# A change to a kernel

A Trainium2 kernel in raw Bass. Each change is traced through the code before it is run; then its result is given, and at the end why.

## The inputs

From the reference program:

~~~python
D_MODEL = 1024
BATCH = 1
SEQ = 1024
DEPTH = 1
HEAD_DIM = 64
SB_HEADS = 8
SB_WIDTH = SB_HEADS * HEAD_DIM
CONV_GROUPS = 4
CONV_WIDTH_CH = CONV_GROUPS * HEAD_DIM
MEM_HEADS = 4
MEM_WIDTH = MEM_HEADS * HEAD_DIM
MIX_WIDTH = SB_WIDTH + CONV_WIDTH_CH + MEM_WIDTH
N_MEM = 256
CONV_K = 3
SB_BLOCK = 128
EPS = 1e-6
SPLIT_POINTS = [
    SB_WIDTH,
    2 * SB_WIDTH,
    3 * SB_WIDTH,
    3 * SB_WIDTH + CONV_WIDTH_CH,
    3 * SB_WIDTH + 2 * CONV_WIDTH_CH,
    3 * SB_WIDTH + 3 * CONV_WIDTH_CH,
    3 * SB_WIDTH + 3 * CONV_WIDTH_CH + MEM_WIDTH,
]
PROJ_WIDTH = 3 * SB_WIDTH + 3 * CONV_WIDTH_CH + MEM_WIDTH + MIX_WIDTH
_first_inputs = first_inputs
_narrow_inputs = first_inputs
GRID_W = 64
CTX_LEN = 256
N_Q_HEADS = 8
N_KV_HEADS = 2
Q_GROUP = N_Q_HEADS // N_KV_HEADS
ATT_Q_W = N_Q_HEADS * HEAD_DIM
ATT_KV_W = N_KV_HEADS * HEAD_DIM
Q_BLOCK = 128
ROPE_THETA = 10000.0
ROPE_AXIS_DIM = HEAD_DIM // 2
HY_W = D_MODEL // 4
HY_ORDER = 2
HY_SHORT = 3
def setup_inputs(seed=0):
    out = dict(first_inputs(seed))
    for name, value in second_inputs(seed + 1).items():
        if name != "x":
            out[name + "_2"] = value
    for name, value in third_inputs(seed + 2).items():
        if name != "x":
            out[name + "_3"] = value
    return out
def setup_inputs(seed=0):
    import zlib
    import numpy as np
    out = dict(_drawn_inputs(seed))
    spreads = {}
    factors = {'ctx_2': 8.0,
     'c_ctx_2': 4.371,
     'norm1_g_2': 7.047,
     'norm2_g_2': 7.163,
     'q_gain_2': 8.0,
     'k_gain_2': 8.0,
     'hy_short_b_2': 8.0,
     'hy_f_b1_2': 7.163,
     'hy_f_b2_2': 6.294,
     'hy_f_freq_2': 8.0}
    for name, (base, spread) in spreads.items():
        noise = np.random.default_rng([zlib.crc32(name.encode()), seed]).standard_normal(out[name].shape)
        drawn = base * np.exp(spread * noise) if base else spread * noise
        out[name] = jnp.asarray(drawn.astype(out[name].dtype))
    for name, factor in factors.items():
        out[name] = (out[name] * factor).astype(out[name].dtype)
    return out
~~~

## The kernel

This version passes the check below. Parts that the changes do not touch are left out, as marked.

~~~python
from contextlib import ExitStack
import numpy as np
import concourse.bass as bass
from concourse import mybir
from concourse.bass import ds
F32 = mybir.dt.float32
I32 = mybir.dt.int32
U32 = mybir.dt.uint32
ALU = mybir.AluOpType
ACT = mybir.ActivationFunctionType
AX = mybir.AxisListType
P = 128
T = 1024
HALF = 512
D = 1024
KD = D // P
# ... lines 17 to 32 left out
    def sb(self, name, shape, dt=F32):
        return self.ctx.enter_context(self.nc.sbuf_tensor(f"{self.name}_{name}", shape, dt))
    def ps(self, name, shape):
        return self.ctx.enter_context(self.nc.psum_tensor(f"{self.name}_{name}", shape, F32))
    def sem(self, name):
        self.sems.append(self.nc.alloc_semaphore(f"{self.name}_{name}"))
        return self.sems[-1]
    def block(self):
        return self.ctx.enter_context(self.nc.Block())
# ... lines 42 to 48 left out
def gemm_phase(nc, name, acts, w_dram, K, w_col0, n_cols, tokens=T, act_dram=None, out_dram=None, out_row0=0,
# ... lines 50 to 60 left out
    with Phase(nc, name) as ph:
# ... lines 62 to 74 left out
        copied = [ph.sem(f"copied{s}") for s in range(2)]
        gained, pool_step, out_free = ph.sem("gained"), ph.sem("pool_step"), [ph.sem(f"out_free{s}") for s in range(2)]
        w_view = w_dram.rearrange("(c p) n -> p c n", p=P)
        block = ph.block()
# ... lines 79 to 167 left out
        def _(act):
            def copy_out(i, s, m=P):
                act.wait_ge(out_free[s], i * 16 + 16)
                for h, (t0, tn) in enumerate(halves):
# ... lines 172 to 176 left out
                    else:
                        nc.scalar.activation(out_sb[s][0:m, t0:t0 + tn], acc[s][h][0:m, 0:tn], ACT.Copy).then_inc(copied[s], 1)
                if out_dram is not None:
                    act.wait_ge(copied[s], i * NH + 2 * NH)
                    act.dma_start(out_dram[ds((i * 2 + s) * P + out_row0, m), :], out_sb[s][0:m, :]).then_inc(out_free[s], 16)
            for s in range(2):
                act.sem_inc(copied[s], NH)
# ... lines 184 to 193 left out
def transpose_phase(nc, name, ident, src_dram, dst, tokens):
    KC = src_dram.shape[1] // P
    NB = KC // 4
    pairs = tokens // P // 2
    with Phase(nc, name) as ph:
        rows = [ph.sb(f"rows{s}", [P, KC * P]) for s in range(2)]
        turned = [[ph.ps(f"turned{s}{b}", [P, 4, P]) for b in range(NB)] for s in range(2)]
        rows_loaded = [ph.sem(f"rows_loaded{s}") for s in range(2)]
        turned_ready = [ph.sem(f"turned_ready{s}") for s in range(2)]
        copied = [ph.sem(f"copied{s}") for s in range(2)]
        block = ph.block()
        @block.sync
        def _(sp):
            def load(i, s):
                sp.dma_start(rows[s][:, :], src_dram[ds((i * 2 + s) * P, P), :]).then_inc(rows_loaded[s], 16)
            for s in range(2):
                load(0, s)
            if pairs > 1:
                with sp.Fori(1, pairs) as i:
                    for s in range(2):
                        sp.wait_ge(turned_ready[s], i * NB)
                        load(i, s)
        @block.tensor
        def _(pe):
            with pe.Fori(0, pairs) as i:
                for s in range(2):
                    pe.wait_ge(rows_loaded[s], i * 16 + 16)
                    pe.wait_ge(copied[s], i * NB + NB)
                    for b in range(NB):
                        for c in range(4):
                            tr = nc.tensor.transpose(turned[s][b][:, c, :], rows[s][:, (4 * b + c) * P:(4 * b + c + 1) * P],
                                                     ident[:, :])
                        tr.then_inc(turned_ready[s], 1)
        @block.vector
        def _(dve):
            for s in range(2):
                dve.sem_inc(copied[s], NB)
            with dve.Fori(0, pairs) as i:
                for s in range(2):
                    for b in range(NB):
# ... lines 234 to 239 stand in the diff
    KC = len(chunks)
    SQUARES = 4
    halves = [(h, min(HALF, tokens - h)) for h in range(0, tokens, HALF)]
    with Phase(nc, name) as ph:
# ... lines 244 to 248 left out
        src_loaded = [ph.sem(f"src_loaded{c}") for c in range(KC if src_dram is not None else 0)]
# ... lines 250 to 253 left out
        block = ph.block()
# ... lines 255 to 257 left out
        def _(sp):
            if src_dram is not None:
                for c in range(KC):
                    sp.dma_start(src[:, c, :], src_dram[c]).then_inc(src_loaded[c], 16)
# ... lines 262 to 271 left out
            if store_dram is not None:
                done = len(halves) * KC
                sp.wait_ge(shifted if shift_cols is not None else scaled, done)
                for c in range(KC):
                    sp.dma_start(store_dram[c], dst[:, c, :]).then_inc(stored, 16)
                sp.wait_ge(stored, 16 * KC)
        @block.scalar
        def _(act):
            act.preload_act_table_set("natural_log_exp_and_others")
            n = m = 0
            def squares(k):
# ... lines 283 to 285 left out
                for c in groups[g][0]:
                    if src_dram is not None and h == 0:
# ... lines 288 to 292 left out
            def shift(k):
# ... lines 294 to 296 left out
                for c in groups[g][0]:
                    act.wait_ge(scaled, m + 1)
                    nc.scalar.activation(dst[:, c, t0:t0 + tn], dst[:, c, t0:t0 + tn], ACT.Identity,
                                         bias=shift_cols[:, c:c + 1]).then_inc(shifted, 1)
# ... lines 301 to 317 left out
        def _(pe):
            n = 0
            for k, (h, g) in enumerate(steps):
                t0, tn = halves[h]
                if k >= 2:
                    pe.wait_ge(mean_ready, k - 1)
                for j, c in enumerate(groups[g][0]):
                    pe.wait_ge(square_ready, n + 1)
                    nc.tensor.matmul(sums[k % 2][:, 0:tn], sum_matrix[:, :], square[n % SQUARES][:, 0:tn], start=(j == 0),
                                     stop=(j == len(groups[g][0]) - 1)).then_inc(square_used, 1)
                    n += 1
# ... lines 329 to 362 left out
def norm_gemm_phase(nc, name, ones, src, w_dram, n_cols, g_vec, out_dram, scale_cols=None, shift_cols=None, final_g=None,
# ... lines 364 to 371 left out
    double = final_g is not None
# ... lines 373 to 404 left out
        copied, out_free = [ph.sem(f"copied{s}") for s in range(2)], [ph.sem(f"out_free{s}") for s in range(2)]
        gate_sig = [ph.sem(f"gate_sig{s}") for s in range(2)]
        w_view = w_dram.rearrange("(c p) n -> p c n", p=P)
        block = ph.block()
# ... lines 409 to 502 left out
            def sum_squares(h):
                for p in range(KC // 2):
                    for w in range(WAYS):
                        pe.wait_ge(pair_ready, pair_count(h, p, w))
                        nc.tensor.matmul(sums[w][h][:, :], ones[:, :], pair[w][p][:, :], start=(p == 0),
                                         stop=(p == KC // 2 - 1)).then_inc(pair_used, 1)
# ... lines 509 to 660 left out
def late_norm_gemm_phase(nc, name, ones, src, w_dram, n_cols, g_vec, out_dram, final_g=None, gate_pair=None, gate_shift=0):
# ... lines 662 to 668 left out
    double = final_g is not None
    rest_col = gate_pair * 2 * P if gate_shift else n_cols // P * P
    WAYS = 2 if double else 1
    with Phase(nc, name) as ph:
# ... lines 673 to 696 left out
        copied, out_free = [ph.sem(f"copied{s}") for s in range(2)], [ph.sem(f"out_free{s}") for s in range(2)]
        gate_sig, gated_ready = [ph.sem(f"gate_sig{s}") for s in range(2)], [ph.sem(f"gated_ready{s}") for s in range(2)]
        w_view = w_dram.rearrange("(c p) n -> p c n", p=P)
        block = ph.block()
# ... lines 701 to 725 left out
        def _(act):
# ... lines 727 to 735 left out
            def inverse(h):
# ... lines 737 to 739 left out
                if double:
                    nc.scalar.activation(first_inv[h][:, :], log_sum[0][h][:, :], ACT.Exp, scale=-1.0).then_inc(factor_ready, 1)
                    act.wait_ge(sum_scaled, h + 1)
                    nc.scalar.activation(log_sum[1][h][:, :], log_sum[1][h][:, :], ACT.Ln, scale=1.0 / D,
                                         bias=eps[:, 0:1]).then_inc(log_ready, 1)
# ... lines 745 to 754 left out
            def gate_and_store(i, s):
                for h in range(NH):
                    act.wait_ge(copied[s], i * NH + (NH + h + 1))
# ... lines 758 to 760 left out
            for s in range(2):
                act.sem_inc(copied[s], NH)
# ... lines 763 to 788 left out
        def _(pe):
            def sum_squares(h):
                for p in range(KC // 2):
                    for w in range(WAYS):
                        pe.wait_ge(pair_ready, pair_count(h, p, w))
                        nc.tensor.matmul(sums[w][h][:, :], ones[:, :], pair[w][p][:, :], start=(p == 0),
                                         stop=(p == KC // 2 - 1)).then_inc(pair_used, 1)
# ... lines 796 to 802 left out
            def tile(i, s, m=P):
                pe.wait_ge(w_split[s], i + 1)
                pe.wait_ge(copied[s], i * NH + NH)
# ... lines 806 to 808 left out
            half_tile(0, 0, 0, arriving=True)
            pe.wait_ge(w_split[1], 1)
# ... lines 811 to 818 stand in the diff
            for i, s, m in rest:
                tile(i, s, m)
        @block.vector
        def _(dve):
# ... lines 823 to 846 left out
            def scale_out(i, s, m=P):
                dve.wait_ge(out_free[s], i * 16 + 16)
                for h in range(NH):
                    dve.wait_ge(acc_ready[s], i * NH + (h + 1))
                    tt(out_sb[s][0:m, at(h)], acc[s][h][0:m, :], inv[h][0:m, :], ALU.mult).then_inc(copied[s], 1)
# ... lines 852 to 858 left out
            if double:
# ... lines 860 to 917 left out
def latent_attend_phase(nc, name, ident, causal, n_heads, q_rows, qr_rows, k_rows, kr_rows, v_rows, out_rows, scale, xT, x_spill):
    NQ = T // P
    NU = n_heads * NQ
    PROBS, STATS, AHEAD = 4, 4, 2
# ... lines 922 to 943 left out
        turned = [ph.ps(f"turned{b}", [P, 4, P]) for b in range(2)]
# ... lines 945 to 950 left out
        turned_ready, turned_copied, o_ready, o_copied = (ph.sem("turned_ready"), ph.sem("turned_copied"), ph.sem("o_ready"),
                                                          ph.sem("o_copied"))
        stored = [ph.sem(f"stored{b}") for b in range(2)]
        x_spilled = ph.sem("x_spilled")
        block = ph.block()
# ... lines 956 to 1135 left out
def head_attend_phase(nc, name, ident, ones, n_heads, per_kv, q_rows, k_rows, v_rows, out_rows, nk, scale, prefetch=()):
    NQ, NB = T // P, nk // P
    NT, NKV = n_heads * NQ, n_heads // per_kv
    NV = NKV // 2
    TURNS = [(b, min(4, NB - b)) for b in range(0, NB, 4)]
    NG = len(TURNS)
# ... lines 1142 to 1144 left out
    STATS, PROBS = 4, 3
# ... lines 1146 to 1165 left out
        turned = [ph.ps(f"turned{b}", [P, 4, P]) for b in range(2)]
# ... lines 1167 to 1176 left out
        turned_ready, hi_ready, lo_ready = ph.sem("turned_ready"), ph.sem("hi_ready"), ph.sem("lo_ready")
# ... lines 1178 to 1180 left out
        block = ph.block()
# ... lines 1182 to 1443 left out
def stick_phase(nc, name, ident, neg_future, qT, kT, vT, out_rows, n_heads):
    NQ = T // P
# ... lines 1446 to 1472 left out
        turned = [ph.ps(f"turned{b}", [P, 4, P]) for b in range(2)]
# ... lines 1474 to 1479 left out
        turned_ready, turned_copied, o_ready, o_copied = (ph.sem("turned_ready"), ph.sem("turned_copied"), ph.sem("o_ready"),
                                                          ph.sem("o_copied"))
        stored = [ph.sem(f"stored{b}") for b in range(2)]
        block = ph.block()
# ... lines 1484 to 1660 left out
        block = ph.block()
        @block.sync
        def _(sp):
            for dst, src in pairs:
                sp.dma_start(dst, src).then_inc(loaded, 16)
            sp.wait_ge(loaded, 16 * len(pairs))
MOD_STEPS = (4, 4, 4)
def modulation_rows(nc, acc, w, silu, cs):
    for c in cs:
        mm = nc.tensor.matmul(acc, silu[:, :, c], w[:, c, :], start=(c == 0), stop=(c == KD - 1))
    return mm
def turn_rows(nc, out, rows, ident):
    for b in range(rows.shape[1] // P):
        tr = nc.tensor.matmul(out[:, b, :], rows[:, b * P:(b + 1) * P], ident[0:2, 0:2], start=True, stop=True)
# ... lines 1675 to 1677 left out
    NB, RING = b_mod.shape[1] // P, 3
# ... lines 1679 to 1681 left out
        before, after, acc = ([ph.sb(f"{n}{s}", [P, T]) for s in range(2)] for n in ("before", "after", "acc"))
        vec_rows, sig = ph.sb("vec_rows", [NB + 2 * KD, P]), ph.sb("sig", [P, 2 * KD])
        w = [ph.sb(f"w{s}", [P, KD, HALF]) for s in range(RING)]
        turned = ph.ps("turned", [P, NB + 2 * KD])
        rows = [ph.sb(f"rows{s}", [2, HALF]) for s in range(2)]
        made = [ph.ps(f"made{s}", [2, HALF]) for s in range(2)]
# ... lines 1688 to 1691 left out
        step_done, made_ready, rows_ready, turned_ready, cols_ready = (ph.sem("step_done"), ph.sem("made_ready"), ph.sem("rows_ready"),
                                                                       ph.sem("turned_ready"), ph.sem("cols_ready"))
        block = ph.block()
# ... lines 1695 to 1733 left out
        def _(act):
            act.wait_ge(vec_turned, 1)
            nc.scalar.activation(sig[:, :], turned[:, NB:], ACT.Sigmoid).then_inc(sig_ready, 1)
# ... lines 1737 to 1772 left out
def query_key_phase(nc, name, ident, block_ones, rot, src_rows, q_gain, k_gain, cos_d, sin_d, dst_rows, copies, w_mod, silu, bias, cols, first, n_steps):
    NQ = len(src_rows)
# ... lines 1775 to 1779 left out
    with Phase(nc, name) as ph:
# ... lines 1781 to 1786 left out
        rows = [ph.sb(f"rows{s}", [2, HALF]) for s in range(2)]
        made = [ph.ps(f"made{s}", [2, HALF]) for s in range(2)]
        made_cols = ph.ps("made_cols", [P, 4 * n_steps, 2])
        x_loaded, w_loaded = [ph.sem(f"x_loaded{n}") for n in range(NQ)], [ph.sem(f"w_loaded{s}") for s in range(RING)]
        gains_loaded, tables_loaded, copied, stored = ph.sem("gains_loaded"), ph.sem("tables_loaded"), ph.sem("copied"), ph.sem("stored")
# ... lines 1792 to 1795 left out
        made_ready, rows_ready, turned_ready, cols_ready = ph.sem("made_ready"), ph.sem("rows_ready"), ph.sem("turned_ready"), ph.sem("cols_ready")
        block = ph.block()
# ... lines 1798 to 1849 left out
        def _(pe):
            def modulation(todo):
                for n, c in todo:
                    if c == 0:
                        pe.wait_ge(w_loaded[n % RING], 16 * (n // RING + 1))
                        if n >= 2:
                            pe.wait_ge(rows_ready, n - 1)
                    mm = modulation_rows(nc, made[n % 2][:, :], w[n % RING], silu, [c])
                    if c == KD - 1:
                        mm.then_inc(made_ready, 1)
# ... lines 1860 to 1932 left out
        block = ph.block()
        @block.tensor
        def _(pe):
            for j, (n, c, h) in enumerate(steps):
                if j >= 2:
                    pe.wait_ge(parts_ready, 2 * (j - 1))
                nc.tensor.matmul(moved[j % 2][:, :], rot[:, :], src[:, c, h * HALF:(h + 1) * HALF], start=True,
                                 stop=True).then_inc(moved_ready, 1)
        @block.vector
        def _(dve):
            for j, (n, c, h) in enumerate(steps):
                t = slice(h * HALF, (h + 1) * HALF)
                if j >= 2:
                    dve.wait_ge(out_ready, j - 1)
                nc.vector.tensor_tensor(cos_part[j % 2][:, :], src[:, c, t], cos[:, t], ALU.mult).then_inc(parts_ready, 1)
                dve.wait_ge(moved_ready, j + 1)
                nc.vector.tensor_tensor(sin_part[j % 2][:, :], moved[j % 2][:, :], sin[:, t], ALU.mult).then_inc(parts_ready, 1)
                dve.wait_ge(parts_ready, 2 * (j + 1))
                nc.vector.tensor_tensor(out[n][:, t], cos_part[j % 2][:, :], sin_part[j % 2][:, :], ALU.add).then_inc(out_ready, 1)
        @block.sync
        def _(sp):
            for n in range(len(chunks)):
                sp.wait_ge(out_ready, 2 * n + 2)
                rows = dst_rows[n]
                sp.dma_start(rows, out[n][0:rows.shape[0], :]).then_inc(stored, 16)
            sp.wait_ge(stored, 16 * len(chunks))
# ... lines 1959 to 1962 left out
    for _ in range(2):
# ... lines 1964 to 1980 left out
def hyena_filter_phase(nc, name, ident, ones, featsT, w1, b1, w2, b2, w3, freq, decay, bias, rows, taps_w, taps_b, short, tables, table_hi,
                       table_lo, delta, gain, gain_cols, xT, x_spill, w_mod, silu, mod_bias, cols, first):
    F, E = w1.shape[1], w1.shape[0]
    NT, NC, NJ = T // P, rows.shape[0] // P, 8
# ... lines 1985 to 1987 left out
    n_steps, w_view = MOD_STEPS[2], w_mod.rearrange("(c p) n -> p c n", p=P)
    conv_at = {1: 2, 3: 3, 5: 4, 6: 5}
    with Phase(nc, name) as ph:
# ... lines 1991 to 1999 left out
        taps, bias_sb = ph.sb("taps", [P, NC, 3]), ph.sb("bias", [P, NC])
        line = [ph.sb(f"line{s}", [P, T + 2]) for s in range(2)]
        acc = [ph.sb(f"acc{s}", [P, T]) for s in range(2)]
        total = ph.sb("total", [P, W])
        mod_w = [ph.sb(f"mod_w{s}", [P, KD, HALF // 2]) for s in range(2)]
        mod_rows = ph.sb("mod_rows", [2, n_steps * HALF])
        made = ph.ps("made", [2, 2 * P])
        mod_loaded, mod_used, cols_made = [ph.sem(f"mod_loaded{s}") for s in range(2)], ph.sem("mod_used"), ph.sem("cols_made")
        rows_made, rows_turned = ph.sem("rows_made"), ph.sem("rows_turned")
        norm = ph.ps("norm", [P, W])
        pre = [ph.ps(f"pre{h}", [P, W]) for h in range(2)]
# ... lines 2011 to 2016 left out
        coef_loaded, padded, bias_loaded, spilled = ph.sem("coef_loaded"), ph.sem("padded"), ph.sem("bias_loaded"), ph.sem("spilled")
        line_loaded, line_first, line_step = [ph.sem(f"line_loaded{s}") for s in range(2)], ph.sem("line_first"), ph.sem("line_step")
# ... lines 2019 to 2024 stand in the diff
            def load_line(c):
# ... lines 2026 to 2035 left out
            def load_mod(n):
                if n >= 2:
                    sp.wait_ge(mod_used, n - 1)
                c0 = first * HALF + n * 2 * P
                sp.dma_start(mod_w[n % 2][:, :, :], w_view[:, :, c0:c0 + 2 * P]).then_inc(mod_loaded[n % 2], 16)
# ... lines 2041 to 2045 left out
            for dst, src in ((feats[:, :], featsT), (w1_sb[:, :], w1), (w2_sb[:, :], w2), (w3_sb[:, :], w3)):
                sp.dma_start(dst, src).then_inc(loaded, 16)
# ... lines 2048 to 2050 left out
                sp.dma_start(taps[:, :, i], taps_w[i].rearrange("(c p) -> p c", p=P),
                             allow_slow_non_contiguous=True).then_inc(coef_loaded, 16)
# ... lines 2053 to 2071 stand in the diff
            for i in range(2, NT):
                load_decay(i)
                if i + 3 < 2 * n_steps:
                    load_mod(i + 3)
# ... lines 2076 to 2084 left out
                sp.wait_ge(line_stored[s], 16 * (NC // 2))
        @block.tensor
# ... lines 2087 to 2103 stand in the diff
                for d in range(2):
                    mm = nc.tensor.matmul(norm[:, :], ones[:, :], size[i % 2][:, d, :], start=(i == 0 and d == 0),
                                          stop=(i == NT - 1 and d == 1))
                mm.then_inc(summed, 1)
            for i in range(NT):
# ... lines 2109 to 2112 left out
                    mm = nc.tensor.matmul(taps_ps[i % 2][:, d, :], hidden[1][:, e + 2 * u * P:2 * (u + 1) * P:2], w3_sb[:, d * W:(d + 1) * W],
                                          start=True, stop=True)
# ... lines 2115 to 2121 stand in the diff
            turn_rows(nc, pre[1][:, 0:8 * n_steps].rearrange("p (b r) -> p b r", r=2), mod_rows, ident).then_inc(rows_turned, 1)
            pe.wait_ge(gain_ready, 1)
            for c in range(2):
                tr = nc.tensor.transpose(pre[0][:, c * P:(c + 1) * P], gain[:, 256 + c * P:256 + (c + 1) * P], ident[:, :])
            tr.then_inc(gain_turned, 1)
        @block.vector
        def _(dve):
            def conv(c):
                s = c % 2
                for n in (1, 2):
                    if n == 1:
                        dve.wait_ge(line_first, c + 1)
                    else:
                        dve.wait_ge(line_step, c + 1)
# ... lines 2136 to 2144 stand in the diff
            dve.wait_ge(loaded, 16 * 7)
            count = 0
            for layer in range(2):
                for h in range(2):
                    dve.wait_ge(pre_ready, 2 * layer + h + 1)
                    nc.vector.tensor_scalar(hidden[layer][:, h * W:(h + 1) * W], pre[h][0:F, :], consts[:, layer:layer + 1],
                                            consts[:, 2:3], ALU.add, ALU.mult).then_inc(done, 1)
# ... lines 2152 to 2163 stand in the diff
                dve.wait_ge(decay_loaded[i % 2], 16 * (i // 2 + 1))
                if i >= 2:
# ... lines 2166 to 2175 left out
                nc.vector.tensor_tensor(region(e, 0)[:, u, :], filt[i % 2][:, 0, :], filt[i % 2][:, 1, :], ALU.add).then_inc(pair_ready, 1)
                nc.vector.tensor_tensor(region(e, 1)[:, u, :], filt[i % 2][:, 0, :], filt[i % 2][:, 1, :],
# ... lines 2178 to 2185 stand in the diff
            dve.wait_ge(bias_loaded, 16)
            nc.vector.tensor_tensor(delta[:, :], delta[:, :], norm[:, :], ALU.mult).then_inc(delta_ready, 1)
# ... lines 2188 to 2191 left out
            nc.vector.tensor_copy(gain_cols[:, :], pre[0][:, 0:2 * P:P]).then_inc(cols_ready, 1)
            dve.wait_ge(cols_ready, 1)
            dve.wait_ge(rows_turned, 1)
            nc.vector.tensor_tensor(cols[:, 4 * first:4 * (first + n_steps), :], pre[1][:, 0:8 * n_steps].rearrange("p (b r) -> p b r", r=2),
                                    mod_bias[:, 4 * first:4 * (first + n_steps)].rearrange("p (b o) -> p b o", o=1).to_broadcast([P, 4 * n_steps, 2]),
# ... lines 2197 to 2199 left out
        def _(act):
            steps = 7
            def high(j):
                n, b = j // 2, 2 * (j % 2)
                act.wait_ge(raw_loaded[j % 4], 16 * (j // 4 + 1))
                nc.scalar.activation(table_hi[n][:, b:b + 2, :], raw[j % 4][:, :, :], ACT.Copy).then_inc(raw_hi, 1)
            def first_tap(c):
# ... lines 2207 to 2213 left out
                nc.scalar.activation(acc[s][:, :], line[s][:, 0:T], ACT.Identity, scale=taps[:, c, 0:1],
                                     bias=bias_sb[:, c:c + 1]).then_inc(line_first, 1)
# ... lines 2216 to 2228 stand in the diff
                    first_tap(conv_at[i])
                act.wait_ge(filt_ready, i + 1)
# ... lines 2231 to 2236 stand in the diff
                n, b = j // 2, 2 * (j % 2)
                pool.wait_ge(raw_hi, j + 1)
                nc.gpsimd.tensor_tensor(table_lo[n][:, b:b + 2, :], raw[j % 4][:, :, :], table_hi[n][:, b:b + 2, :].bitcast(F32),
                                        ALU.subtract).then_inc(raw_lo, 1)
            pool.wait_ge(raw_lo, NJ)
def hyena_spectrum_phase(nc, name, ident, short, tables, table_hi, table_lo, delta, gain, gain_cols, xT, x_spill, hy):
    W, C, NU = HALF, 256, 4
    CO, SO, CE, SE = range(4)
    region = lambda e, kind: xT[:, 2 * (2 * kind + e):2 * (2 * kind + e) + 2, :].rearrange("p a (b n) -> p (a b) n", n=W)
    H = xT[:, :, :].rearrange("p (r a) (b n) -> p r (a b) n", r=4, n=W)
    stages = [(1, 0, CO), (1, 1, SO), (0, 0, CE), (0, 1, SE)]
    NM = 8
    with Phase(nc, name) as ph:
# ... lines 2250 to 2272 left out
        block = ph.block()
        @block.sync
        def _(sp):
# ... lines 2276 to 2288 left out
            for half in range(2):
                sp.wait_ge(y_ready, 2 * (6 + 2 * half))
                sp.dma_start(xT[:, half:KD:2, :], x_spill[:, half:KD:2, :]).then_inc(x_back, 16)
# ... lines 2292 to 2298 left out
        def _(pe):
            def turn(src, ready):
                for b in range(4):
                    for n in range(2):
                        t0 = b // 2 + 2 * (2 * (b % 2) + n) * P
                        for c in range(2):
                            tr = nc.tensor.transpose(back_ps[b][:, n * C + c * P:n * C + (c + 1) * P],
# ... lines 2306 to 2454 left out
        def _(pool):
            for n in range(2):
                for k in range(NU):
                    pool.wait_ge(back_hi_ready, NU * n + k + 1)
                    nc.gpsimd.tensor_tensor(back_lo[n][:, k, :], work[:, k, :], back_hi[n][:, k, :].bitcast(F32),
                                            ALU.subtract).then_inc(back_ready, 1)
# ... lines 2461 to 2555 left out
    NJ, RING = len(chunks), 4
# ... lines 2557 to 2572 left out
        block = ph.block()
# ... lines 2574 to 2663 left out
        def _(pool):
            for j in range(NJ):
                pool.wait_ge(tab_hi_ready, j + 1)
                nc.gpsimd.tensor_tensor(tab_lo[j % 3][:, 1, :], raw[j % RING][:, 1, :], tab_hi[j % 3][:, 1, :].bitcast(F32),
                                        ALU.subtract).then_inc(sin_lo_ready, 1)
# ... lines 2669 to 2672 left out
    for rows in branches:
# ... lines 2674 to 2698 left out
        block = ph.block()
# ... lines 2700 to 2893 left out
def mix_phase(nc, name, ones, y, gate, gate_rows, groups, gains, w_dram, xT):
    HC, NT, W = 4, KD, HALF
# ... lines 2896 to 2898 left out
    NP, NG = KD // 2, len(groups)
# ... lines 2900 to 2916 left out
        block = ph.block()
# ... lines 2918 to 2920 left out
        def _(sp):
            def load_w(n):
                if n >= 2:
                    sp.wait_ge(w_lo_ready, n - 1)
                sp.dma_start(w_raw[n % 2][:, :, :], w_dram[:, n * P:(n + 1) * P].rearrange("(c p) m -> p c m", p=P)).then_inc(w_loaded[n % 2], 16)
            load_w(0)
            load_w(1)
            for c in range(0, KD, 2):
                load_columns(sp, gain[:, c:c + 2], gains[c // 2], gain_loaded)
            for n in range(2, NT):
                load_w(n)
            for c in range(KD):
                sp.wait_ge(acts_ready, c + 1)
                sp.dma_start(gate[:, c, :], gate_rows(c)[:, at(1)]).then_inc(gate_loaded[c], 16)
        @block.tensor
        def _(pe):
            def sum_squares(h, p):
                x = NP * h + p
                g = group_of[2 * p]
                pe.wait_ge(pair_ready, x + 1)
                if h and p == pairs_to[g] - pairs_of[g]:
                    pe.wait_ge(log_ready, g + 1)
                nc.tensor.matmul(sums[g][:, :], ones[:, :], square[2 * (p % 2)][:, :], start=(p == pairs_to[g] - pairs_of[g]),
                                 stop=(p == pairs_to[g] - 1)).then_inc(pair_summed, 1)
# ... lines 2945 to 2986 left out
            def high(h, c):
                x = KD * h + c
                act.wait_ge(scaled, x + 1)
                if h and c < HC:
                    act.wait_ge(first_half_done, 2)
                elif h:
                    act.wait_ge(acc_ready, NT)
                nc.scalar.activation(acts_hi[:, c, :], gate[:, c, :], ACT.Copy).then_inc(acts_hi_ready, 1)
# ... lines 2995 to 3085 left out
        def _(pool):
            for n in range(NT):
                pool.wait_ge(w_hi_ready, n + 1)
                nc.gpsimd.tensor_tensor(w_lo[n][:, :, :], w_raw[n % 2][:, :, :], w_hi[n][:, :, :].bitcast(F32), ALU.subtract).then_inc(w_lo_ready, 1)
def route_phase(nc, name, ident, iota_row, iota_col, hT, w_sb, w_loaded, h_dram, token_of_slot, weight_of_slot, xT, x_spill):
    NT, E = T // P, N_EXPERTS
# ... lines 3092 to 3100 left out
        turned = [ph.ps(f"turned{b}", [P, 4, P]) for b in range(2)]
# ... lines 3102 to 3117 left out
        turned_ready, turned_copied, x_stored = ph.sem("turned_ready"), ph.sem("turned_copied"), ph.sem("x_stored")
        block = ph.block()
        @block.sync
        def _(sp):
            sp.dma_start(x_spill, xT[:, :, :]).then_inc(x_stored, 16)
            for t in range(NT):
                sp.wait_ge(turned_copied, 2 * t + 2)
                sp.dma_start(h_dram[t * P:(t + 1) * P, :], h_rows[t % 2][:, :]).then_inc(stored[t % 2], 16)
            for b in range(2):
                sp.wait_ge(stored[b], 16 * (NT // 2))
            sp.wait_ge(x_stored, 16)
# ... lines 3129 to 3233 left out
def expert_phase(nc, name, ident, h_dram, token_of_slot, weight_of_slot, w_gate, w_up, w_down, sums_dram, xT, x_spill):
    E, NT = N_EXPERTS, T // P
    NF = FF // HALF
    NJ = NF // 2
# ... lines 3238 to 3244 left out
        rows = ph.sb("rows", [P, D])
# ... lines 3246 to 3253 left out
        turned, x_turned = ph.ps("turned", [P, 4, P]), ph.ps("x_turned", [P, 4, P])
# ... lines 3255 to 3263 left out
        turned_ready, act_hi_ready, actT_ready = ph.sem("turned_ready"), ph.sem("act_hi_ready"), ph.sem("actT_ready")
        y_ready = ph.sem("y_ready")
        block = ph.block()
# ... lines 3267 to 3492 left out
    NT = T // P
    with Phase(nc, name) as ph:
        rows = [ph.sb(f"rows{s}", [P, D]) for s in range(2)]
        turned = [[ph.ps(f"turned{s}{b}", [P, 4, P]) for b in range(2)] for s in range(2)]
        loaded = [ph.sem(f"loaded{s}") for s in range(2)]
        turned_ready, added = ph.sem("turned_ready"), ph.sem("added")
        block = ph.block()
        @block.sync
        def _(sp):
            for t in range(NT):
                if t >= 2:
                    sp.wait_ge(turned_ready, 2 * (t - 1))
                sp.dma_start(rows[t % 2][:, :], src_dram[t * P:(t + 1) * P, :]).then_inc(loaded[t % 2], 16)
        @block.tensor
        def _(pe):
            for t in range(NT):
                pe.wait_ge(loaded[t % 2], 16 * (t // 2 + 1))
                if t >= 2:
                    pe.wait_ge(added, KD * (t - 1))
                for b in range(2):
                    for j in range(4):
                        f = 4 * b + j
                        tr = nc.tensor.transpose(turned[t % 2][b][:, j, :], rows[t % 2][:, f * P:(f + 1) * P], ident[:, :])
                    tr.then_inc(turned_ready, 1)
        @block.vector
        def _(dve):
            for t in range(NT):
                for f in range(KD):
                    dve.wait_ge(turned_ready, 2 * t + f // 4 + 1)
                    out = x[:, f, t * P:(t + 1) * P]
                    nc.vector.scalar_tensor_tensor(out=out, in0=turned[t % 2][f // 4][:, f % 4, :], scalar=gain[:, f:f + 1],
                                                   in1=out, op0=ALU.mult, op1=ALU.add).then_inc(added, 1)
def latent_phase(nc, name, ones, rot, lat_rows, kr_rows, q_gain, kv_gain, w_uq, w_ukv, positions, freq_col, uq, ukv, qr, kr):
    H, QW = MLA_HEADS, NOPE + ROPE
# ... lines 3527 to 3544 left out
        rope, turned = ([ph.sb(f"{n}{i}", [P, T]) for i in range(3)] for n in ("rope", "turned"))
# ... lines 3546 to 3559 left out
        acc_ready, copied = ph.sem("acc_ready"), ph.sem("copied")
        stored = [ph.sem(f"stored{s}") for s in range(RING)]
        angle_step, tables_ready = ph.sem("angle_step"), ph.sem("tables_ready")
        moved_ready, cos_ready, sin_ready, turned_ready, turned_stored = (ph.sem("moved_ready"), ph.sem("cos_ready"), ph.sem("sin_ready"),
                                                                          ph.sem("turned_ready"), ph.sem("turned_stored"))
        block = ph.block()
# ... lines 3566 to 3616 left out
            def high(u):
                g, h = units[u]
                for c in groups[g][0]:
                    act.wait_ge(scaled, chunks_of.index((c, h)) + 1)
                    nc.scalar.activation(acts_hi[:, c, at(h)], lat[:, c, at(h)], ACT.Copy).then_inc(hi_ready, 1)
# ... lines 3622 to 3662 left out
            def sum_squares(u):
                g, h = units[u]
                if u >= 2:
                    pe.wait_ge(log_ready, u - 1)
                for j, c in enumerate(groups[g][0]):
                    n = chunks_of.index((c, h))
                    pe.wait_ge(square_ready, n + 1)
                    nc.tensor.matmul(sums[u % 2][:, :], ones[:, :], square[n % 4][:, :], start=(j == 0),
                                     stop=(j == len(groups[g][0]) - 1)).then_inc(square_used, 1)
# ... lines 3672 to 3755 left out
RC = RW // P
# ... lines 3757 to 3771 left out
        bias, cols, mix = ph.sb("bias", [P, 2, RC]), ph.sb("cols", [P, 3, RC]), ph.sb("mix", [P, 3 * RC + 1])
# ... lines 3773 to 3790 left out
        block = ph.block()
# ... lines 3792 to 3995 left out
    after = (row < col).astype(np.float32)
# ... lines 3997 to 4027 left out
        block = ph.block()
# ... lines 4029 to 4077 left out
        def _(pool):
            for tile in be_bd + bd:
                nc.gpsimd.memset(tile, 0.0).then_inc(zeroed, 1)
# ... lines 4081 to 4218 left out
        turned = [ph.ps(f"turned{b}", [P, NP, P]) for b in range(2)]
# ... lines 4220 to 4225 left out
        block = ph.block()
# ... lines 4227 to 4250 left out
        def _(pool):
            for s in range(2):
                nc.gpsimd.memset(ux_bd[s][:, :, :], 0.0).then_inc(ux_zeroed, 1)
# ... lines 4254 to 4303 left out
        def _(act):
            act.wait_ge(ux_zeroed, 2)
            for c in range(NCH):
                act.wait_ge(ux_ready, c + 1)
                if c >= 2:
                    act.wait_ge(sy_ready, c - 1)
                src = ux_ps[c % 2][:, :, :, :].rearrange("p q a n -> p (q a) n")
                for h in range(2):
                    r = slice(64 * h, 64 * h + 64)
                    copy = nc.scalar.activation(ux_bd[c % 2][r, :, r], src[r, :, :], ACT.Copy)
                copy.then_inc(ux_copied, 1)
# ... lines 4315 to 4360 left out
def last_phase(nc, name, ident, ones, block_ones, mix_rows, wkv_rows, gate_rows, bonus, ln_g, ln_b, w_dram, post_g, xT, x_spill, out_dram, ahead):
    HC, NT, W = 4, KD, HALF
    with Phase(nc, name) as ph:
# ... lines 4364 to 4374 left out
        rows = [ahead[:, 8 + b, :] for b in range(4)] + [ahead[:, 4 + b, :] for b in range(4)]
        log_col, inv_col = ph.sb("log_col", [P, 8]), ph.sb("inv_col", [P, 8])
        acc = [ph.ps(f"acc{j}", [P, W]) for j in range(4)]
        turned = [ph.ps(f"turned{b}", [P, 4, P]) for b in range(3)]
# ... lines 4379 to 4395 left out
        block = ph.block()
# ... lines 4397 to 4620 left out
        def _(dve):
# ... lines 4622 to 4634 left out
            def norm(h, r):
# ... lines 4636 to 4692 left out
            for r in range(HC):
                center(1, r)
                if r >= 2:
                    norm(1, r - 2)
            norm(1, 2)
            norm(1, 3)
# ... lines 4699 to 4707 left out
        def _(pool):
            for n in range(NT):
                pool.wait_ge(w_hi_ready, n + 1)
                nc.gpsimd.tensor_tensor(w_lo[n][:, :, :], w_raw[n % 4], w_hi[n][:, :, :].bitcast(F32), ALU.subtract).then_inc(w_lo_ready, 1)
# ... lines 4712 to 4717 left out
W1 = GATE1 + D
# ... lines 4719 to 4723 left out
W2 = GATE2 + 3 * D
N_CTX = 256
# ... lines 4726 to 4729 left out
W3 = Z3 + D
MLA_HEADS, NOPE, ROPE = 4, 128, 64
# ... lines 4732 to 4736 left out
def first_block(nc, A, C, M, xT):
    ident, ones = C["ident"], C["ones"]
    scratch = lambda n, rows, cols=T: nc.dram_tensor(n, [rows, cols], F32).ap()
# ... lines 4740 to 4746 stand in the diff
        with Phase(nc, "b1m") as m:
# ... lines 4748 to 4750 left out
            gemm_phase(nc, "mem_kv", memT, A["w_mem_kv"][0], D, 0, 2 * MEM_W, tokens=N_MEM, out_dram=mem_kv)
# ... lines 4752 to 4754 left out
        conv_modulation_phase(nc, "conv", ident, lambda c: at(U1)(c), lambda c: at(C1)(c), lambda c: at(B1)(c), A["conv_w"][0], A["conv_b"][0],
                              y[:, SB_W // P:SB_W // P + 2, :], [A["c_2"][0], A["c_ctx_2"]], A["b_mod_2"], A["w_mod_2"][0],
                              M["silu"], M["bias"], M["cols"], MOD_STEPS[0])
# ... lines 4758 to 4764 left out
def second_block(nc, A, C, M, xT):
    ident, ones, block_ones = C["ident"], C["ones"], C["block_ones"]
# ... lines 4767 to 4771 left out
    all_chunks = [(list(range(KD)), D)]
    with Phase(nc, "b2"):
# ... lines 4774 to 4777 left out
        with Phase(nc, "b2c") as c:
# ... lines 4779 to 4782 left out
            gemm_phase(nc, "ctx_kv", ctxT, w_in, D, K2, 256, tokens=N_CTX, out_dram=pc)
            norm_phase(nc, "ctx_k_norm", block_ones, k_sb, k_sb, [([0], 64)], [A["k_gain_2"][0]], tokens=N_CTX,
                       src_dram=[pc[0:P, :]], store_dram=[kx[:, T:T + N_CTX]])
        norm_gemm_phase(nc, "b2_in", ones, xT, w_in, W2, A["norm1_g_2"][0], p, scale_cols=scale1, shift_cols=shift1,
                        final_g=A["g_final"])
        query_key_phase(nc, "qk", ident, block_ones, C["pair_rot"], rows_of(p, Q2, 5), A["q_gain_2"][0], A["k_gain_2"][0], A["grid_cos"], A["grid_sin"],
                        rows_of(q) + [kx[:, 0:T]], [(vx[:, 0:T], p[V2:V2 + P, :]), (vx[:, T:T + N_CTX], pc[P:2 * P, :])],
                        A["w_mod_2"][0], M["silu"], M["bias"], cols, MOD_STEPS[0], MOD_STEPS[1])
        head_attend_phase(nc, "gqa", ident, ones, 8, 4, lambda h: q[h * 64:h * 64 + 64, :], lambda g: kx[g * 64:g * 64 + 64, :],
                          lambda c: vx[:, :], lambda h: att[h * 64:h * 64 + 64, :], T + N_CTX, 64 ** -0.5)
        x_spill = nc.dram_tensor("x_spill", [P, KD, T], F32).ap()
        hyena(nc, A, C, M, p, hy, xT, x_spill)
# ... lines 4795 to 4809 left out
def hyena(nc, A, C, M, p, hy, xT, x_spill):
    ident, ones, W = C["ident"], C["ones"], 256
    short = nc.dram_tensor("hy_short", [3 * W, T], F32).ap()
    with Phase(nc, "hy") as m:
        table_hi = [m.sb(f"table_hi{n}", [P, 4, HALF], F32R) for n in range(4)]
        table_lo = [m.sb(f"table_lo{n}", [P, 4, HALF], F32R) for n in range(4)]
        delta, gain, gain_cols = m.sb("delta", [P, 2 * W]), m.sb("gain", [P, 2 * W]), m.sb("gain_cols", [P, 2])
# ... lines 4817 to 4821 left out
def third_block(nc, A, C, xT, out):
    ident, ones, block_ones = C["ident"], C["ones"], C["block_ones"]
# ... lines 4824 to 4828 left out
    x_spill = nc.dram_tensor("x_spill3", [P, KD, T], F32).ap()
# ... lines 4830 to 4849 left out
    ident, ones = C["ident"], C["ones"]
# ... lines 4851 to 4862 left out
def three_blocks(nc, A, out):
    with Phase(nc, "top") as top:
        squares = top.sb("squares", [P, len(SQUARE_CONSTANTS), P])
        xT = top.sb("xT", [P, KD, T])
        load_phase(nc, "constants", [(squares[:, :, :], A["squares"].rearrange("m p n -> p m n"))])
        C = {n: squares[:, j, :] for j, n in enumerate(SQUARE_CONSTANTS)}
# ... lines 4869 to 4909 left out
    ph = np.stack([np.outer(2 * u + e, u) % T * (2 * np.pi / T) for e in range(2)])
# ... lines 4911 to 4917 left out
    arrays, A = {}, {}
# ... lines 4919 to 4921 left out
        A[name] = nc.dram_tensor(f"in_{name}", a.shape, mybir.dt.from_np(a.dtype), kind="ExternalInput").ap()
# ... lines 4923 to 4926 left out
~~~

## The check

Each version is built for the chip and then run in the instruction-level simulator with its race detector on. The run must end, and the outputs must be finite and agree with the reference within bounds. A version can fail by a data race, a semaphore race, a deadlock, NaN or inf, wrong values, a read of memory that it has not written, or a refusal by the build. The simulator fills memory that was never written with NaN and refuses most reads of bytes that still belong to an earlier tile.

## Change 1, to the kernel above

~~~diff
--- before.py
+++ after.py
@@ -234,6 +234,40 @@
                         dve.wait_ge(turned_ready[s], i * NB + (b + 1))
                         nc.vector.tensor_copy(dst[:, 4 * b:4 * b + 4, ds((i * 2 + s) * P, P)],
                                               turned[s][b][:, :, :]).then_inc(copied[s], 1)
+def first_turn_phase(nc, name, ident, src_dram, dst):
+    NT, NB, ROWS = T // P, KD // 4, 8
+    with Phase(nc, name) as ph:
+        rows = [ph.sb(f"rows{s}", [P, D]) for s in range(ROWS)]
+        turned = [[ph.ps(f"turned{s}{b}", [P, 4, P]) for b in range(NB)] for s in range(4)]
+        rows_loaded, turned_ready = [ph.sem(f"rows_loaded{s}") for s in range(ROWS)], [ph.sem(f"turned_ready{b}") for b in range(NB)]
+        copied = [ph.sem(f"copied{b}") for b in range(NB)]
+        block = ph.block()
+        @block.sync
+        def _(sp):
+            for s in range(ROWS):
+                sp.dma_start(rows[s][:, :], src_dram[s * P:(s + 1) * P, :]).then_inc(rows_loaded[s], 16)
+        @block.tensor
+        def _(pe):
+            for s in range(NT):
+                pe.wait_ge(rows_loaded[s], 16)
+                for b in range(NB):
+                    if s >= 4:
+                        pe.wait_ge(copied[b], s - 3)
+                    for c in range(4):
+                        tr = nc.tensor.transpose(turned[s % 4][b][:, c, :], rows[s][:, (4 * b + c) * P:(4 * b + c + 1) * P], ident[:, :])
+                    tr.then_inc(turned_ready[b], 1)
+        @block.vector
+        def _(dve):
+            for s in range(NT):
+                dve.wait_ge(turned_ready[0], s + 1)
+                nc.vector.tensor_copy(dst[:, 0:4, s * P:(s + 1) * P], turned[s % 4][0][:, :, :]).then_inc(copied[0], 1)
+            dve.wait_ge(copied[0], NT)
+        @block.scalar
+        def _(act):
+            for s in range(NT):
+                act.wait_ge(turned_ready[1], s + 1)
+                nc.scalar.activation(dst[:, 4:8, s * P:(s + 1) * P], turned[s % 4][1][:, :, :], ACT.Copy).then_inc(copied[1], 1)
+            act.wait_ge(copied[1], NT)
 def norm_phase(nc, name, sum_matrix, src, dst, groups, g_vecs, tokens=T, scale_cols=None, shift_cols=None, src_dram=None,
                store_dram=None, eps=EPS, bound=ALU.add, ahead=()):
     chunks = [c for g, _ in groups for c in g]
@@ -811,8 +845,11 @@
             half_tile(0, 1, 0)
             half_tile(0, 0, 1, arriving=True)
             sum_squares(0)
+            if not double:
+                sum_squares(1)
             half_tile(0, 1, 1)
-            sum_squares(1)
+            if double:
+                sum_squares(1)
             with pe.Fori(1, full_pairs) as i:
                 for s in range(2):
                     tile(i, s)
@@ -2019,6 +2056,7 @@
         line_done, line_stored = ph.sem("line_done"), [ph.sem(f"line_stored{s}") for s in range(2)]
         total_ready, gain_ready, delta_ready, gain_turned, cols_ready = (ph.sem("total_ready"), ph.sem("gain_ready"), ph.sem("delta_ready"),
                                                                          ph.sem("gain_turned"), ph.sem("cols_ready"))
+        made_in = lambda n: made[:, :] if n % 2 == 0 else (norm if n == 1 else pre[1])[0:2, 0:2 * P]
         block = ph.block()
         @block.sync
         def _(sp):
@@ -2053,19 +2091,19 @@
             load_columns(sp, bias_sb[:, :], taps_b, coef_loaded)
             for c in range(2):
                 load_line(c)
-            for n in range(2):
-                load_mod(n)
+            load_mod(0)
             for j in range(4):
                 load_raw(j)
-            load_mod(2)
+            load_mod(1)
+            sp.dma_start(x_spill[:, :, :], xT[:, :, :]).then_inc(spilled, 16)
             for i in range(2):
                 load_decay(i)
-            sp.dma_start(x_spill[:, :, :], xT[:, :, :]).then_inc(spilled, 16)
-            sp.dma_start(delta[:, :], bias.rearrange("o w -> (o w)").partition_broadcast(P)).then_inc(bias_loaded, 16)
+            load_mod(2)
             load_mod(3)
             for j in range(4, NJ):
                 load_raw(j)
             load_mod(4)
+            sp.dma_start(delta[:, :], bias.rearrange("o w -> (o w)").partition_broadcast(P)).then_inc(bias_loaded, 16)
             for c in range(2):
                 store_line(c)
                 load_line(c + 2)
@@ -2087,17 +2125,17 @@
         def _(pe):
             def modulation(n):
                 pe.wait_ge(mod_loaded[n % 2], 16 * (n // 2 + 1))
-                if n:
-                    pe.wait_ge(rows_made, n)
-                modulation_rows(nc, made[:, :], mod_w[n % 2], silu, range(KD)).then_inc(mod_used, 1)
+                if n >= 2:
+                    pe.wait_ge(rows_made, n - 1)
+                modulation_rows(nc, made_in(n), mod_w[n % 2], silu, range(KD)).then_inc(mod_used, 1)
             pe.wait_ge(loaded, 16 * 7)
             for layer, (w_sb, x) in enumerate(((w1_sb, feats), (w2_sb, hidden[0]))):
                 if layer:
                     pe.wait_ge(hidden_ready, layer)
                 for h in range(2):
                     nc.tensor.matmul(pre[h][0:F, :], w_sb[:, :], x[:, h * W:(h + 1) * W], start=True, stop=True).then_inc(pre_ready, 1)
-                for n in range(2):
-                    modulation(2 * layer + n)
+                for n in range(1 + layer):
+                    modulation(layer + n)
             pe.wait_ge(hidden_ready, 2)
             def sizes(i):
                 pe.wait_ge(size_ready, i + 1)
@@ -2115,7 +2153,7 @@
                 mm.then_inc(taps_ready, 1)
                 if i >= 1:
                     sizes(i - 1)
-                if i in (1, 2, 3, 4):
+                if i + 3 < 2 * n_steps:
                     modulation(i + 3)
             sizes(NT - 1)
             pe.wait_ge(rows_made, 2 * n_steps)
@@ -2136,9 +2174,6 @@
                     nc.vector.scalar_tensor_tensor(out=acc[s][:, :], in0=line[s][:, n:n + T], scalar=taps[:, c, n:n + 1],
                                                    in1=acc[s][:, :], op0=ALU.mult,
                                                    op1=ALU.add).then_inc(line_step if n == 1 else line_done, 1)
-            def mod_row(n):
-                dve.wait_ge(mod_used, n + 1)
-                nc.vector.tensor_copy(mod_rows[:, n * 2 * P:(n + 1) * 2 * P], made[:, :]).then_inc(rows_made, 1)
             for s in range(2):
                 nc.vector.memset(line[s][:, 0:1], 0.0).then_inc(padded, 1)
                 nc.vector.memset(line[s][:, T + 1:], 0.0).then_inc(padded, 1)
@@ -2152,12 +2187,7 @@
                 count += 2
                 dve.wait_ge(done, count)
                 count = reduce_angle(nc, dve, done, count, hidden[layer][:, :], turns[:, :], 0.0)
-                if layer:
-                    mod_row(1)
                 conv(layer)
-                mod_row(2 * layer)
-                if layer:
-                    mod_row(3)
             dve.wait_ge(spilled, 16)
             for i in range(NT):
                 e, u = chunks[i]
@@ -2178,8 +2208,6 @@
                                         ALU.subtract).then_inc(pair_ready, 1)
                 if i in conv_at:
                     conv(conv_at[i])
-                if i in (2, 3, 4, 5):
-                    mod_row(i + 2)
             dve.wait_ge(pair_ready, 2 * NT)
             dve.wait_ge(summed, NT)
             nc.vector.tensor_scalar(total[:, :], norm[:, :], float(T), None, ALU.mult).then_inc(total_ready, 1)
@@ -2216,13 +2244,16 @@
             def sine(layer):
                 act.wait_ge(done, (layer + 1) * (2 + steps))
                 nc.scalar.activation(hidden[layer][:, :], hidden[layer][:, :], ACT.Sin).then_inc(hidden_ready, 1)
+            def mod_row(n):
+                act.wait_ge(mod_used, n + 1)
+                nc.scalar.activation(mod_rows[:, n * 2 * P:(n + 1) * 2 * P], made_in(n), ACT.Copy).then_inc(rows_made, 1)
             first_tap(0)
             for j in range(4):
                 high(j)
             sine(0)
             first_tap(1)
-            for j in range(4, NJ):
-                high(j)
+            mod_row(0)
+            mod_row(1)
             sine(1)
             for i in range(NT):
                 if i in conv_at:
@@ -2231,6 +2262,10 @@
                 if i >= 2:
                     act.wait_ge(summed, i - 1)
                 nc.scalar.activation(size[i % 2][:, :, :], filt[i % 2][:, :, :], ACT.Abs).then_inc(size_ready, 1)
+                if i + 2 < 2 * n_steps:
+                    mod_row(i + 2)
+                if i + 4 < NJ:
+                    high(i + 4)
         @block.gpsimd
         def _(pool):
             for j in range(NJ):
@@ -4740,7 +4775,7 @@
     p = scratch("proj1", W1)
     mem_kv = scratch("mem_kv", 2 * MEM_W, N_MEM)
     all_chunks = [(list(range(KD)), D)]
-    transpose_phase(nc, "b1_turn", ident, A["x"][0], xT, T)
+    first_turn_phase(nc, "b1_turn", ident, A["x"][0], xT)
     late_norm_gemm_phase(nc, "b1_in", ones, xT, A["w_in"][0], W1, A["g_in"][0], p, gate_pair=GATE1 // (2 * P))
     with Phase(nc, "b1") as b1:
         y, gate = b1.sb("y", [P, KD, T]), b1.sb("gate", [P, KD, HALF])
~~~

### Trace

1. Hunks in order.
 - New `first_turn_phase`: eight `rows` tiles, `turned[4][2]` of [P,4,P], per-slot `rows_loaded`, per-half `turned_ready[b]` and `copied[b]`; DVE copies half 0, ACT half 1.
 - `late_norm_gemm_phase` PE: `sum_squares(1)` goes ahead of `half_tile(0, 1, 1)` when not `double`.
 - `hyena_filter_phase`: `made_in(n)` selects `made`, `norm` or `pre[1]`. The SP order changes. PE `modulation` waits on `rows_made` one step later and is called at new places. `mod_row` moves from DVE to ACT. `high(4..7)` moves into the ACT loop.
 - `first_block` calls the new phase.

2. Space of the new phase. `rows` is 8 x 4 KiB = 32 KiB per partition, against 8 KiB before; beside it are `xT` (32 KiB) and `squares`, far from the limit as printed. PSUM is 4 x 2 tiles x 4 x 128 x 4 B = 2 KiB each, exactly 8 banks. Could an outer phase hold a bank? The printed top phase allocates only SBUF in what is shown. The rest of it is left out, so this remains a small risk.

3. New phase, trips. At s=0 PE waits `rows_loaded[0]` at 16, turns four blocks into `turned[0][0]` and increments `turned_ready[0]` to 1, then does b=1. At s=4 it waits `copied[b]` >= 1, so the copy from slot 0 has finished. At s=7 it waits for 4, which is copy 3 out of slot 3. Columns `(4*b+c)*P` end at 1024 = D. DVE at s waits for s+1 on `turned_ready[0]` and writes chunks 0 to 3; ACT writes chunks 4 to 7. DVE and ACT read different banks. PE fills slot 4+s only after that bank's own copy, so no bank has two engines at once.

4. New phase, semaphores. Each `rows_loaded[s]` gets one DMA of 16, so no two DMAs share a count. `turned_ready[b]` comes from PE alone. `copied[0]` comes from DVE and `copied[1]` from ACT. Every `rows` slot is written once. The increment sits on the last transpose of four; the Trainium skill's TensorE page says matmuls complete in program order, so it covers all four. Both copying engines wait for NT at the end. ACT reads PSUM and writes fp32 to SBUF, which is legal.

5. `late_norm`, not `double`. Order is now tiles (0,0,0), (0,1,0), (0,0,1), sums 0, sums 1, tile (0,1,1). Could the makers of the half-1 pairs wait for tile (0,1,1)? `scale_out(0,0)` at h=1 multiplies by `inv[1]`, which needs `sum_squares(1)`, and it waits only for `acc_ready[0]`. The first DVE wait on `acc_ready[1]` for tile (0,1,1) is in `split(1,1)`, naturally after that. The pair makers for half 1 therefore already had to precede it on DVE. The pair-making lines are left out; nothing printed closes a cycle. The sums use their own tiles, with start at p=0.

6. Hyena modulation counts. `MOD_STEPS[2]` is 4, so n runs 0 to 7. PE: layer 0 does n=0; layer 1 does `range(2)`, n=1 and 2; loop i=0..4 does 3..7. ACT: 0 and 1 before `sine(1)`, then i=0..5 does 2..7. All eight occur once, in order; `rows_made` reaches 8, the value PE waits for. Columns n*256 end at 2048, the width of `mod_rows`.

7. Is `norm` free for n=1, and is it read before `sizes(0)` starts on it? Modulation 1 is the first write. `sizes(0)` is issued at i=1. `modulation(3)` at i=0 waits `rows_made` >= 2, which only `mod_row(1)` can complete. PE then starts on `norm` with `start=(i == 0 and d == 0)`, overwriting the old partial values and clearing the bank's bits. Ordered.

8. Is `pre[1]` free for n=3? DVE reads `pre[1]` in layer 1 with `tensor_scalar`, counted by `done`; `sine(1)` waits for 18 and increments `hidden_ready` to 2, and PE waits for 2 before the loop. n=5 waits `rows_made` >= 4 (row 3 read), n=7 waits for 6 (row 5 read). `turn_rows` writes `pre[1]` after 8. For `made`: n=2 waits for 1, n=4 for 3, n=6 for 5, each the preceding reader of `made`. PE writing one tile while ACT reads the other could collide only in a shared bank. The rows are 1 KiB, but `norm` and `pre` hold W fp32 columns, a full bank each as W is used, so `made` does not share with them.

9. Cycle question, prologue. SP issues mod 0, raw 0..3, mod 1, the spill, decay 0 and 1, mod 2 (needs `mod_used` 1), then mod 3 (needs 2). PE modulation 1 follows the layer-1 matmuls, which need `hidden_ready` 1 from `sine(0)`, ahead of `mod_row(0)` on ACT. Modulation 2 needs `rows_made` 1. `mod_row(1)` needs `mod_used` 2, and modulation 1 has no `rows_made` wait. `sine(1)` follows. No ring.

10. Cycle question, loop. At trip i PE modulation i+3 needs `rows_made` i+2, made by `mod_row(i+1)` at ACT trip i-1. ACT trip i runs `mod_row(i+2)`, from PE trip i-1. At i=0: modulation 3 needs 2, and `mod_row(2)` needs modulation 2. At i=4: modulation 7 needs 6, from ACT trip 3. At i=5: `mod_row(7)` needs `mod_used` 8, from PE trip 4. SP: mod 5 after decay 2 needs modulation 3; mod 7 after decay 4 needs modulation 5 at PE trip 2. All refer backwards.

11. `high(4..7)` at ACT trips 0..3 waits for the second fill of `raw[j % 4]`. SP issues those after mod 3, with no dependence on loop trips; slot reuse hangs on the earlier `high(0..3)` and Pool, whose exact wait in `load_raw` is left out. ACT trip 1 runs `first_tap(2)`, whose line comes after mod 4 (needs modulation 2) and `store_line(0)`; conv 0 is done by then.

12. Moved DMAs. DVE still waits `spilled` before its `xT` region writes. `delta` is read only after `bias_loaded` 16. The removed DVE rows leave no DVE reader of `made`; trips 6 and 7 never had that wait, so the `filt` reuse does not depend on it. `mod_w` reuse still waits `mod_used` n-1. ACT Copy is in every table set according to the Trainium skill's ScalarE page, so no wrong table arises.

13. Weighing. The riskiest new access is row 1 in `norm`, closed by `pe.wait_ge(rows_made, n - 1)` at n=3 before `sizes(0)`. Residual doubt lies in the full use of PSUM by the new phase and in left-out pair makers. The forecast is a pass.

Verdict before the run: it passes the check (chance of passing: 89 in 100).

### Result

The version passed the check. It also gave the right result on a Trainium2 chip.

## Why change 1 passed

A near version failed with a data race:

~~~text
PsumBankConflict: PSUM bank conflict (core 0): PE WRITE(filter_made) and the earlier Activation READ(filter_made) both use PSUM bank 0, partitions 0-31, and nothing orders them: the earlier instruction is Activation instruction #1108 and engine PE is only synchronized with Activation instructions through #1106.
Prior Instruction I-11824 : ACT Activation wait:S[filter_mod_used]>=1 out=[dt.float32@filter_mod_rows_set:[[2048, 2], [1, 256]]] in=[dt.float32@filter_made_set:[[512, 2], [1, 256]], 0, 1, 0] func=ActivationFunctionType.Copy  update:S[filter_rows_made]++1
[cut]
~~~

From that version to this one:

~~~diff
--- before.py
+++ after.py
@@ -2041,5 +2041,5 @@
         mod_w = [ph.sb(f"mod_w{s}", [P, KD, HALF // 2]) for s in range(2)]
         mod_rows = ph.sb("mod_rows", [2, n_steps * HALF])
-        made = ph.ps("made", [2, 2, 2 * P])
+        made = ph.ps("made", [2, 2 * P])
         mod_loaded, mod_used, cols_made = [ph.sem(f"mod_loaded{s}") for s in range(2)], ph.sem("mod_used"), ph.sem("cols_made")
         rows_made, rows_turned = ph.sem("rows_made"), ph.sem("rows_turned")
@@ -2057,4 +2057,5 @@
         total_ready, gain_ready, delta_ready, gain_turned, cols_ready = (ph.sem("total_ready"), ph.sem("gain_ready"), ph.sem("delta_ready"),
                                                                          ph.sem("gain_turned"), ph.sem("cols_ready"))
+        made_in = lambda n: made[:, :] if n % 2 == 0 else (norm if n == 1 else pre[1])[0:2, 0:2 * P]
         block = ph.block()
         @block.sync
@@ -2127,5 +2128,5 @@
                 if n >= 2:
                     pe.wait_ge(rows_made, n - 1)
-                modulation_rows(nc, made[:, n % 2, :], mod_w[n % 2], silu, range(KD)).then_inc(mod_used, 1)
+                modulation_rows(nc, made_in(n), mod_w[n % 2], silu, range(KD)).then_inc(mod_used, 1)
             pe.wait_ge(loaded, 16 * 7)
             for layer, (w_sb, x) in enumerate(((w1_sb, feats), (w2_sb, hidden[0]))):
@@ -2246,5 +2247,5 @@
             def mod_row(n):
                 act.wait_ge(mod_used, n + 1)
-                nc.scalar.activation(mod_rows[:, n * 2 * P:(n + 1) * 2 * P], made[:, n % 2, :], ACT.Copy).then_inc(rows_made, 1)
+                nc.scalar.activation(mod_rows[:, n * 2 * P:(n + 1) * 2 * P], made_in(n), ACT.Copy).then_inc(rows_made, 1)
             first_tap(0)
             for j in range(4):
~~~

The tightest spot is modulation 1. `if n >= 2: pe.wait_ge(rows_made, n - 1)` lets PE run one step ahead, so PE can write row 1 while ACT still reads row 0.

The near version kept both rows in `made`, [2, 2, 256] fp32, which is 2 KiB or one bank. Its message shows the ACT read waiting on `filter_mod_used` >= 1, which is `mod_row(0)`. The PE write is not named; it is likely modulation 1, because modulation 2 waits for `rows_made` 1.

The rule is in the message and the PSUM page: two engines may not touch one bank and quadrant without order, even at different columns.

Here `made_in` sends even rows to `made` and odd ones to `norm` (n = 1) or `pre[1]`, which are other banks. Two steps share a buffer only when n - 2 has been read: n = 2, 4, 6 wait for 1, 3, 5, and n = 5, 7 wait for 4, 6.

The borrowed banks are free. `norm` meets its first `sizes(0)` after modulation 3, which waits for `rows_made` 2. DVE's last prologue read of `pre[1]` precedes `sine(1)`, which waits for `done` 18 and raises `hidden_ready` to 2. `turn_rows` waits for `rows_made` 8.

The trace in hindsight. The forecast was right. Steps 7 and 8 decided it: they treat separate banks, the freeing of `norm` and `pre[1]`, and the lag of one row, which became the near version's fault only because both of its rows lay in one bank; the lag itself is the same in this version.

Step 5 is false in "it waits only for `acc_ready[0]`": `scale_out(0, 0)` first waits `dve.wait_ge(out_free[s], i * 16 + 16)`, so `out_free[0]` >= 16 as well. The point about the order of sums survives.

Steps 2, 5 and 11 rested in part on left-out lines (outer PSUM use, the pair makers, the wait in `load_raw`). The pass settles that the PSUM fits, and that no deadlock or race was met there in the simulator. The chip result was right too, for the run made. The other counts recompute as written.

To carry over. When a wait is loosened so that TensorE writes one buffer while another engine reads its partner, check that the two lie in different PSUM banks or quadrants, and that any borrowed bank's earlier reader and next writer are ordered by a wait.
